# Transformer trunk with two attention mixers and two feed-forward blocks

A Trainium2 kernel in Tile, and a series of changes to it. Each change is traced through the code, then its result is given.

The kernel keeps 528 tokens of 1024 features in SBUF and runs `mixer_a`, `ffn(0)`, `mixer_b` and `ffn(1)`, with the weights and the activations they multiply held as high and low F32R tiles. In `ffn`, `norm` writes `x[0]`, the first token half, through `xf` tiles of tag `ah`, while `x[1]` comes from a `norm` call in the mixer before it, and the first projections are made plainly. From f = 2 on, `up_pair` forms two projections from seven block products, whose combined activations `TT` are prepared by `sums` in tiles of tags `ah` and `al`. The activated results `acts[f]` take one slot each of `ah` and `al`, eight slots per tag, until `down` reads them. Tile derives all semaphores and slot releases from the recorded accesses, while `defer`, `poll` and `flush` fix the order in which the code emits work.

## The inputs

The reference program's inputs, by name, type and shape:

~~~text
x: float32 [1, 512, 1024]
meta_tokens: float32 [16, 1024]
rel_table: float32 [32, 8]
ln_attn_g: float32 [2, 1024]
ln_ffn_g: float32 [2, 1024]
w_in_a: float32 [1, 1024, 2120]
w_o_a: float32 [1, 1024, 1024]
qn_a: float32 [1, 128]
kn_a: float32 [1, 128]
kv_norm_g: float32 [1024]
w_kv_b: float32 [1024, 2048]
kn_b: float32 [64]
w_q_b: float32 [1, 1024, 1024]
qn_b: float32 [1, 64]
lam_q1: float32 [1, 64]
lam_k1: float32 [1, 64]
lam_q2: float32 [1, 64]
lam_k2: float32 [1, 64]
subln_b: float32 [1, 128]
w_o_b: float32 [1, 1024, 1024]
w_up: float32 [2, 1024, 5632]
conv_w: float32 [2, 3, 5632]
conv_b: float32 [2, 5632]
w_down: float32 [2, 2816, 1024]
~~~

## The kernel

This version passes the check below. Parts that the changes do not touch are left out, as marked.

~~~python
import heapq
import math
import concourse.bass as bass
import concourse.tile as tile
from concourse import mybir
from concourse._compat import with_exitstack
from concourse.masks import make_identity
F32 = mybir.dt.float32
F32R = mybir.dt.float32r
AF = mybir.ActivationFunctionType
OP = mybir.AluOpType
PSUM = bass.MemoryType.PSUM
DRAM = bass.MemoryType.DRAM
D = 1024
KC = 8
T = 528
NM = 16
NB = 4
HN = (272, 256)
HO = (0, 272)
NF = 22
EPS = 1e-6
BIG = 1e30
SEL = -3e38
REL0 = 527
NREL = 655
LAM_INIT = 0.8 - 0.6 * math.exp(-0.3)
C_G = 0
C_QA, C_KA, C_QB, C_KB, C_SUB = 40, 41, 42, 43, 44
C_LAM = 45
C_CONV = C_LAM + 256
NPAR = C_CONV + 2 * 4 * 44
def rel_bucket(rel):
    n = abs(rel)
    b = n if n < 8 else 8 + sum(n >= e for e in (12, 16, 23, 32, 46, 64, 91))
    return b + (16 if rel > 0 else 0)
def key_chunk(c):
    return (0, NM) if c == 4 else (NM + 128 * c, 128)
def q_cols(i):
    return (0, NM) if i < 0 else (NM + 128 * i, 128)
def n_keys(i):
    return NM if i < 0 else 144 + 128 * i
class Banks:
    def __init__(self, pool, bufs):
        self.p, self.b = pool, bufs
    def tile(self, shape, dt, tag, name, bufs=None):
        return self.p.tile(shape, dt, tag=tag, name=name, bufs=self.b[tag])
class Weights:
    RAW = 3
    RING = {"w": 3, "s": 2}
    def __init__(self, nc, pool, par):
        self.nc, self.pool, self.par = nc, pool, par
        self.units, self.loads, self.raw, self.out = [], [], {}, {}
        self.loaded = self.scaled = self.ready = self.taken = self.freed = 0
        self.held = {"w": 0, "s": 0}
        self.sums, self.summed = {}, 0
        self.extra = None
    def add(self, src, n=8, m=128, g=None, lo="v", fold=None):
        self.units.append(("c", (len(self.loads),), n, m, lo))
        self.loads.append((src, n, m, g, fold))
    def add_pair(self, a, b):
        r = (len(self.loads), len(self.loads) + 1)
        for kind in ("G", "S12", "S34", "A22"):
            self.units.append((kind, r, 8, 128, "p" if kind == "A22" else "v"))
        for src in (a, b):
            self.loads.append((src, 8, 128, None, None))
    def load(self):
        src, n, m, g, fold = self.loads[self.loaded]
        raw = self.pool.tile([128, 8, 128], F32, tag="raw", name="raw", bufs=self.RAW)
        dst = raw[:, :n, :m]
        self.nc.sync.dma_start(dst if fold is None else dst.rearrange("p (a k) c -> p a k c", a=fold), src)
        self.raw[self.loaded] = raw
        self.loaded += 1
    def scale(self):
        src, n, m, g, fold = self.loads[self.scaled]
        if g is not None:
            r = self.raw[self.scaled][:, :n, :m]
            self.nc.gpsimd.tensor_tensor(r, r, self.par[:, g:g + n, None].to_broadcast([128, n, m]), op=OP.mult)
        self.scaled += 1
    def ring(self, kind):
        return "s" if kind in ("S12", "S34") else "w"
    def add_up(self):
        kind, rs = self.units[self.summed][:2]
        if self.ring(kind) == "s":
            g, v = (self.raw[r] for r in rs)
            t = self.extra.tile([128, 8, 128], F32, tag="S", name="S", bufs=2)
# ... lines 87 to 96 left out
    def can_add_up(self):
        if self.summed == len(self.units):
            return False
        kind, rs = self.units[self.summed][:2]
        if self.ring(kind) == "s":
            return self.extra is not None and rs[-1] < self.scaled and len(self.sums) < 2
        return True
    def split(self):
# ... lines 105 to 115 left out
        hi = pool.tile([128, 8, 128], F32R, tag=tag + "hi", name="hi", bufs=self.RING[ring])
        lt = pool.tile([128, 8, 128], F32R, tag=tag + "lo", name="lo", bufs=self.RING[ring])
# ... lines 118 to 135 left out
    def pump(self):
        while True:
            if self.loaded < min(len(self.loads), self.freed + self.RAW):
                self.load()
            elif self.scaled < self.loaded:
                self.scale()
            elif self.can_add_up():
                self.add_up()
            elif self.can_split():
                self.split()
            else:
                return
    def take(self):
        while self.ready <= self.taken:
            r = self.ready
            self.pump()
            assert self.ready > r, "no room for weights"
        w = self.out.pop(self.taken)
        self.taken += 1
        return w
    def done(self, ring="w"):
        self.held[ring] -= 1
        self.pump()
def mm_cost(n):
    return n / 2400 + 0.003
class Trunk:
    def __init__(self, ctx, tc, aps, out):
        self.ctx, self.tc, self.nc, self.a, self.out = ctx, tc, tc.nc, aps, out
        self.clock = 0.0
        self.later, self.seq = [], 0
        self.filler = None
        self.bg, self.rate, self.credit = None, 0.0, 0.0
    def pool(self, name, bufs=1, space=None):
        kw = {} if space is None else {"space": space}
        return self.tc.tile_pool(name=name, bufs=bufs, **kw)
    def pe(self, us):
        self.clock += us
        if self.bg is not None:
            self.credit += us * self.rate
    def defer(self, us, fn):
        self.seq += 1
        heapq.heappush(self.later, (self.clock + us, self.seq, fn))
    def poll(self):
        while self.later and self.later[0][0] <= self.clock:
            heapq.heappop(self.later)[2]()
        while self.bg is not None and self.credit > 0:
            self.step_bg()
    def step_bg(self):
        try:
            self.credit -= next(self.bg)
        except StopIteration:
            self.bg = None
    def flush(self):
        while self.later:
            heapq.heappop(self.later)[2]()
# ... lines 191 to 201 left out
    def drain(self):
        while self.filler is not None:
            c = self.clock
            self.fill(1e6)
            assert self.filler is None or self.clock > c, "filler is blocked"
    def run(self, gen):
        for _ in gen:
            self.poll()
# ... lines 210 to 219 left out
    def lin(self, x, evac, n=8, m=128, start=0, halves=(0, 1), w=None, kw=0, kx=0, done=True, tag="sp"):
        if w is None:
            w = self.wt.take()
        out = self.ps.tile([128, 1024], F32, tag=tag, name="lin")
# ... lines 224 to 230 left out
    def halves(self, name):
        return tuple(self.ps.tile([128, 512], F32, tag="one", name=name) for _ in range(2))
    def lin_many(self, x, jobs, s, n=8):
        for k in range(n):
            for out, w, m, start in jobs:
                self.mm(out, w, x, k, s, m=m, start=start, first=(k == 0), last=(k == n - 1))
            yield
    def setup(self):
# ... lines 239 to 244 left out
        P = self.P
        self.warm = P.tile([128, 2], F32, name="warm")
        nc.vector.memset(self.warm, 1.0)
        self.table(AF.Sqrt)
        ht = P.tile([128, KC, T], F32, name="ht")
# ... lines 250 to 252 left out
        par = self.par = P.tile([128, NPAR], F32, name="par")
# ... lines 254 to 264 left out
        self.ident = P.tile([128, 128], F32, name="ident")
        make_identity(nc, self.ident)
        self.ones = P.tile([128, 2], F32, name="ones")
        nc.vector.memset(self.ones, 1.0)
        self.ind = P.tile([128, 2], F32, name="ind")
# ... lines 270 to 272 left out
        self.eps = P.tile([128, 1], F32, name="eps")
        nc.vector.memset(self.eps, EPS)
        self.gs = P.tile([128, 3], F32, name="gs")
# ... lines 276 to 279 left out
        self.acc = [P.tile([128, HN[s]], F32, name=f"acc{s}") for s in range(2)]
        self.nlam = P.tile([128, 1], F32, name="nlam")
        self.mbias = P.tile([16, 8, 16], F32, name="mbias")
        self.nbias = self.DR.tile([8, 128, NREL], F32, name="nbias")
    def plan_weights(self):
# ... lines 285 to 293 left out
        for g in range(2):
            for j in range(4):
                add(wo[j][:, :, 4 * g:4 * g + 4, :], lo="p" if g == 0 else "v", fold=2)
        self.plan_ffn(0)
        for p in range(4):
            for src, j, g in self.project_order(p):
                add(a[src][j], g=C_G + 8 * g)
        for m in range(KC):
            add(a["w_o_b"][m][:, 0:6, :], n=6)
# ... lines 303 to 306 left out
    def project_order(self, p):
        return [("w_kv", p, 2), ("w_kv", 4 + p, 2), ("w_q", p, 3), ("w_q", 4 + p, 3),
                ("w_kv", 8 + 2 * p, 2), ("w_kv", 9 + 2 * p, 2)]
    PARTS = ((0, 6), (6, 12), (12, 17), (17, 22))
    PLAIN = 2
# ... lines 312 to 323 left out
    def table(self, func, after=None):
        src = self.warm[:, 0:1] if after is None else after
        self.nc.scalar.activation(self.warm[:src.shape[0], 1:2], src, func, scale=0.0)
    def lam(self, tmp):
        nc, par = self.nc, self.par
        lam = tmp.tile([128, 4], F32, name="lam")
        junk = tmp.tile([128, 64], F32, name="junk")
# ... lines 331 to 338 left out
    HALF_REL = ((0, 512), (512, NREL))
    def bias_table(self, ps, tmp):
        nc = self.nc
        b = ps.tile([128, 1024], F32, tag="sp", name="btab")
        for (c0, c1), oh in zip(self.HALF_REL, self.oh):
            row = tmp.tile([8, T], F32, tag="q", name="brow", bufs=16)
            n = c1 - c0
            nc.tensor.matmul(b[:8, c0:c0 + n], self.tab, oh[:, :n], start=True, stop=True)
            nc.vector.tensor_scalar(row[:, :n], b[:8, c0:c0 + n], -1.0, None, op0=OP.mult)
            nc.gpsimd.dma_start(self.nbias[:, :, c0:c1], row[:, None, :n].to_broadcast([8, 128, n]))
        self.pe(2.2)
        big = tmp.tile([64, 64], F32, name="big")
        nc.gpsimd.memset(big, BIG)
        nc.gpsimd.dma_start(
            bass.AP(tensor=self.nbias.tensor, offset=self.nbias.offset + 127 + 464,
                    ap=[[NREL - 1, 64], [128 * NREL, 8], [1, 64]]), big[:, None, :].to_broadcast([64, 8, 64]))
        nc.gpsimd.dma_start(
            self.mbias, bass.AP(tensor=self.nbias.tensor, offset=self.nbias.offset + 127 + 400,
                                ap=[[NREL - 1, 16], [128 * NREL, 8], [1, 16]]))
    def bias(self, pool, i, h, bufs):
# ... lines 359 to 361 left out
        t = pool.tile([128, T], F32, tag="nb", name="nb", bufs=bufs)
# ... lines 363 to 367 left out
    def xtile(self, s):
        n = HN[s] + 8 * s
        full = tuple(self.X.tile([128, 8, n], F32R, tag=f"x{w}{s}", name=f"x{w}{s}") for w in "hl")
        return tuple(t[:, :, 8 * s:] for t in full) + full
    def add_h(self, m, ps, s, start=0, whole=False):
        c0 = start if s == 0 else HO[1]
        c1 = T if s == 1 or whole else HN[0]
        self.nc.vector.tensor_tensor(self.h[m][:, c0:c1], ps[:, 240 + c0:240 + c1], self.h[m][:, c0:c1], op=OP.add)
    def norm_sum(self, tmp, s, m, start=0):
# ... lines 377 to 381 left out
        else:
            sq = tmp.tile([128, T], F32, tag=self.tm[0], name="nsq", bufs=self.tm[1])
            nc.scalar.activation(sq[:, :n], self.h[m][:, c0:c0 + n], AF.Square)
            nc.vector.tensor_tensor(acc, acc, sq[:, :n], op=OP.add)
    def norm(self, tmp, s, dst, g=None, start=0, gap=1.0):
        nc, ps = self.nc, self.ps
        c0, n = (start, HN[s] - start) if s == 0 else (HO[s], HN[s])
        nt = 2 if s == 1 else 4
        w = n // nt
        def stats():
            st = ps.tile([128, 512], F32, tag="one", name="st")
            for c in range(nt):
                nc.tensor.matmul(st[:w, 2 * c:2 * c + 2], self.acc[s][:, c * w:(c + 1) * w], self.ones,
                                 start=True, stop=True)
            r = tmp.tile([128, 16], F32, tag="nr", name="nr", bufs=2)
            nc.scalar.activation(r[:w, 0:2 * nt], st[:w, 0:2 * nt], AF.Sqrt, bias=self.eps[:w], scale=1.0 / D)
            nc.vector.reciprocal(r[:w, 8:8 + 2 * nt], r[:w, 0:2 * nt])
            self.pe(0.214 * nt)
            self.defer(0.5 * gap, lambda: apply(r))
        def apply(r):
            R = ps.tile([128, 512], F32, tag="one", name="R")
            for c in range(nt):
                nc.tensor.transpose(R[:, c * w:(c + 1) * w], r[:w, 8 + 2 * c:9 + 2 * c].to_broadcast([w, 128]),
                                    self.ident[:w, :w])
            self.pe(0.107 * nt)
            dst[s] = self.xtile(s)
            xh, xl = dst[s][:2]
            o = c0 - HO[s]
            for m in range(KC):
                xf = tmp.tile([128, T], F32, tag=self.xx[0], name="nxf", bufs=self.xx[1])
                hm = self.h[m][:, c0:c0 + n]
                if g is None:
                    nc.vector.tensor_tensor(xf[:, :n], hm, R[:, :n], op=OP.mult)
                else:
                    nc.vector.scalar_tensor_tensor(xf[:, :n], hm, self.par[:, g + m:g + m + 1], R[:, :n],
                                                   op0=OP.mult, op1=OP.mult)
                nc.scalar.copy(xh[:, m, o:o + n], xf[:, :n])
                eng = nc.vector if m % 3 == 0 else nc.gpsimd
                eng.tensor_tensor(xl[:, m, o:o + n], xf[:, :n], xh[:, m, o:o + n].bitcast(F32), op=OP.subtract)
        self.defer(gap, stats)
    def token_stats(self, sq, groups):
        st = self.ps.tile([128, 512], F32, tag="one", name="stk")
        rhs = self.ones if groups == 1 else self.ind
        for c in range(6):
            self.nc.tensor.matmul(st[:88, 2 * c:2 * c + 2], sq[:, 88 * c:88 * (c + 1)], rhs, start=True, stop=True)
        self.pe(6 * 0.214)
        return st
    def query_stats(self, sq, rhs, blocks=range(-1, NB)):
        st = self.ps.tile([128, 512], F32, tag="one", name="stq")
        for b in blocks:
            c0, n = q_cols(b)
            c = 2 * b if b >= 0 else 8
            self.nc.tensor.matmul(st[:n, c:c + 2], sq[:, c0:c0 + n], rhs, start=True, stop=True)
        self.pe(len(blocks) * 0.214)
        return st
    def replicate(self, tmp, r, groups):
        nc = self.nc
        R = self.ps.tile([128, 1024], F32, tag="sp", name="Rk")
        if groups > 1:
            w = 128 // groups
            ex = tmp.tile([128, 6, 128], F32, tag="ex", name="ex")
            nc.gpsimd.tensor_scalar(ex[:88].rearrange("p c (g w) -> p c g w", g=groups),
                                    r[:88, :, :, None].to_broadcast([88, 6, groups, w]), 1.0, 1.0,
                                    op0=OP.mult, op1=OP.mult)
# ... lines 446 to 450 left out
    def values(self, vp, vf, tag, dst, bufs=1):
        nc = self.nc
        vt = self.ps.tile([128, 1024], F32, tag="sp", name="vt")
# ... lines 454 to 457 left out
        vh = vp.tile([128, 5, 128], F32R, tag=tag + "h", name="vh", bufs=bufs)
        vl = vp.tile([128, 5, 128], F32R, tag=tag + "l", name="vl", bufs=bufs)
        for n, c0, c1 in ((128, 0, 4), (16, 4, 5)):
            v = vt[:n, 128 * c0:128 * c1].rearrange("p (c d) -> p c d", d=128)
            nc.scalar.copy(vh[:n, c0:c1], v)
            nc.vector.tensor_tensor(vl[:n, c0:c1], v, vh[:n, c0:c1].bitcast(F32), op=OP.subtract)
        dst.append((vh, vl))
    def mixer_a(self):
        nc, par = self.nc, self.par
        self.xx, self.tm = ("xx", 8), ("tm", 3)
        with self.pool("ap") as ap:
            A = {"ap": ap, "ps": self.ps, "x": [None, None]}
# ... lines 470 to 472 left out
    def start_a(self, A):
        nc, ap, ps, x = self.nc, A["ap"], A["ps"], A["x"]
        wt = self.wt
        self.tab = ap.tile([32, 8], F32, name="tab")
        nc.scalar.dma_start(self.tab, self.a["table"])
        self.oh = []
        for c0, c1 in self.HALF_REL:
            self.oh.append(ap.tile([32, T], F32, tag="q", name="oh", bufs=16))
            nc.scalar.dma_start(self.oh[-1][:, :c1 - c0], self.a["onehot"][:, c0:c1])
        for s in (1, 0):
            c0, n = HO[s], HN[s]
            sq = []
            for j in range(4):
                t = ap.tile([128, 2, 272], F32, tag="q", name="nsq", bufs=16)
                nc.scalar.activation(t[:, :, :n], self.hall[:, 2 * j:2 * j + 2, c0:c0 + n], AF.Square)
                sq.append(t)
            for a, b in ((0, 1), (2, 3), (0, 2)):
                nc.vector.tensor_tensor(sq[a][:, :, :n], sq[a][:, :, :n], sq[b][:, :, :n], op=OP.add)
            nc.vector.tensor_tensor(self.acc[s], sq[0][:, 0, :n], sq[0][:, 1, :n], op=OP.add)
            self.norm(ap, s, x, C_G)
            if s == 1:
                self.flush()
                wt.pump()
        jobs = [(ps.tile([128, 1024], F32, tag="sp", name="lin"), wt.take(), m, c)
                for m, c in ((72, 0), (128, NM))]
        jobs.append((self.halves("linh"), wt.take(), 128, NM))
        self.run(self.lin_many(x, jobs, 1))
        self.flush()
        self.run(self.lin_many(x, jobs, 0))
        kp, qp, qp1 = (j[0] for j in jobs)
        A["kst"] = kst = ap.tile([128, T], F32R, tag="q", name="kst", bufs=16)
        A["klst"] = klst = ap.tile([128, T], F32R, tag="q", name="klst", bufs=16)
        wi = ap.tile([128, T], F32, tag="q", name="wi", bufs=16)
# ... lines 506 to 508 left out
        for b in (0, 64):
            nc.vector.tensor_tensor(klst[b:b + 64], kp[0:64, 240:768], kst[0:64].bitcast(F32), op=OP.subtract)
        wt.done()
        A["wq"] = wq = ap.tile([128, 32], F32, name="wq")
        A["qi"] = qi = []
        def index_weights():
            t = ps.tile([128, 512], F32, tag="one", name="wt")
            for i in range(NB):
                nc.tensor.transpose(t[:, 8 * i:8 * i + 8], wi[64:72, NM + 128 * i:NM + 128 * (i + 1)],
                                    self.ident[64:72, 64:72])
            nc.vector.tensor_scalar(wq, t[:, 0:32], 8 ** -0.5, None, op0=OP.mult)
        def evac(p):
            for e in range(2):
                t = ap.tile([128, T], F32R, tag="q", name="qst", bufs=16)
# ... lines 523 to 540 left out
    def index_a(self, A):
# ... lines 542 to 545 left out
        def kv():
            for j in range(2):
                def evac(p):
                    src = p[:, 240:768]
                    kg = ap.tile([128, T], F32, tag="xx", name="kg", bufs=8)
                    sq = ap.tile([128, T], F32, tag="sq", name="sq", bufs=1)
# ... lines 552 to 554 left out
                def stats(kg, sq):
                    st = self.token_stats(sq, 1)
                    r = ap.tile([128, 24], F32, tag="rk", name="rk", bufs=2)
                    nc.scalar.activation(r[:88, 0:12], st[:88, 0:12], AF.Sqrt, bias=self.eps[:88], scale=1.0 / 128)
                    nc.vector.reciprocal(r[:88, 12:24], r[:88, 0:12])
                    self.defer(1.0, lambda: apply(kg, r))
                def apply(kg, r):
                    R = self.replicate(ap, r[:, 12:24].rearrange("p (c g) -> p c g", g=2), 1)
                    nc.vector.tensor_tensor(kg, kg, R, op=OP.mult)
                    kh = ap.tile([128, T], F32R, tag="kh", name="kh", bufs=2)
                    kl = ap.tile([128, T], F32R, tag="kl", name="kl", bufs=2)
# ... lines 566 to 569 left out
            for j in range(2):
                def evac(p, j=j):
                    vf = ap.tile([128, T], F32, tag="sq", name="vf", bufs=1)
                    nc.scalar.copy(vf, p[:, 240:768])
                    self.defer(1.0, lambda: self.values(ap, vf, f"v{j}", A["v"]))
# ... lines 575 to 578 left out
        for i in (3, 2, 1, 0):
            K = n_keys(i)
            W[i] = ap.tile([128, K], F32, name=f"W{i}")
            for h in range(8):
                a = 64 * (h % 2)
                r = ap.tile([128, T], F32, tag="xx", name="rl", bufs=8)
                q = qi[h][:, 128 * i:128 * (i + 1)]
                for k0, k1 in self.spans(K):
                    o = ps.tile([128, 512], F32, tag="one", name="is")[:, :k1 - k0]
# ... lines 588 to 604 left out
    def spans(K):
        return ((0, K),) if K <= 512 else ((0, 272), (272, K))
    GAP_INDEX = 0.66
    RATE_INDEX = 0.45
    RATE_Q = 0.75
    RATE_ATT = 0.35
    def select(self, A):
        nc, ap, W = self.nc, A["ap"], A["W"]
        for i in (3, 2, 1):
            K = n_keys(i)
            w = W[i][:, :K]
            for r in range(16):
                m8 = ap.tile([128, 8], F32, tag="m8", name="m8", bufs=2)
# ... lines 618 to 623 left out
        K = n_keys(0)
        w, v = W[0][64:128, :K], ap.tile([128, K], F32, name="V0")[64:128]
        nc.vector.tensor_scalar(v, w[:, ::-1], -1.0, None, op0=OP.mult)
        for r in range(2):
            m8 = ap.tile([128, 8], F32, tag="m8", name="m8", bufs=2)
# ... lines 629 to 634 left out
    def queries_a(self, A, g):
        nc, ap, ps = self.nc, A["ap"], A["ps"]
        rq = A["rq"][g] = ap.tile([128, 4, 40], F32, name=f"rq{g}")
        def evac(p, hh):
            src = p[:, 240:768]
            qh = ap.tile([128, T], F32R, tag="q", name="qh", bufs=16)
            ql = ap.tile([128, T], F32R, tag="q", name="ql", bufs=16)
            sq = ap.tile([128, T], F32, tag="sq", name="sq", bufs=1)
# ... lines 643 to 662 left out
    def attend_a(self, A):
# ... lines 664 to 668 left out
        og = [[tuple(ap.tile([128, 4, HN[s]], F32R, name=f"o{w}{s}") for w in "hl") for s in range(2)], None]
# ... lines 670 to 673 left out
        def load_bias(j):
            if j < len(jobs):
                g, i, hh = jobs[j]
                nb[j] = self.bias(ap, i, 4 * g + hh, 3)
        def stat(g, i, hh):
            nq = q_cols(i)[1]
            c = 8 * hh + 2 * i if i >= 0 else 32 + 2 * hh
            return [A["rq"][g][:nq, j, c:c + 1] for j in range(2)]
        def prep(j):
# ... lines 683 to 688 left out
            t = ap.tile([128, T], F32, tag="tm", name="tm", bufs=3)
# ... lines 690 to 700 left out
        def score(j):
# ... lines 702 to 707 left out
            xx = ap.tile([128, T], F32, tag="xx", name="xx", bufs=8)
            sm = ap.tile([128, 4], F32, tag="sm", name="sm", bufs=8)
# ... lines 710 to 712 left out
            for k0, k1 in self.spans(K):
                s = ps.tile([128, 512], F32, tag="one", name="sa")[:nq, :k1 - k0]
# ... lines 715 to 736 left out
            def need(s):
                return all((g, i) in finished for i in ((3, 2) if s else (-1, 1, 0)))
            def part(a, s):
                for m in (2 * a, 2 * a + 1):
                    def evac(p, m=m):
                        self.add_h(m, p, s)
                        if g == 1:
                            self.norm_sum(ap, s, m)
# ... lines 745 to 762 left out
        self.next_x = [None, None]
        self.after_h1 = lambda: self.norm(ap, 1, self.next_x, C_G + 8)
        for j in range(2):
            load_bias(j)
# ... lines 767 to 774 left out
        for u, (g, i) in enumerate(units):
# ... lines 776 to 780 left out
            pend = None
            if u + 1 < len(units) and units[u + 1][0] == 1 and g == 0:
                self.drain()
                self.filler = wo(0)
            if g == 1 and u == 5:
                og[1] = [tuple(self.X.tile([128, 8, HN[s]], F32R, tag=f"x{w}{s}", name=f"x{w}{s}") for w in "hl")
                         for s in range(2)]
            for t in range(max(nch + 1, 5)):
# ... lines 789 to 794 left out
                if pend is not None:
                    ci, c, nk, ph, pl = pend
                    if pv is None:
                        pv = ps.tile([128, 512], F32, tag="one", name="pv")
                    for p, (v, pp) in enumerate(((vh, ph), (vh, pl), (vl, ph))):
                        nc.tensor.matmul(pv[:, :4 * nq], v[:nk, c, :], pp[:nk, :, :nq],
                                         start=(ci == 0 and p == 0), stop=(ci == nch - 1 and p == 2))
                    self.pe(3 * mm_cost(4 * nq))
                    pend = None
                if t < nch:
                    c = chunks[t]
                    k0, nk = key_chunk(c)
                    pt = ps.tile([128, 4, 128], F32, tag="one", name="pt")
# ... lines 808 to 811 left out
                    ph = ap.tile([128, 4, 128], F32R, tag="ph", name="ph", bufs=2)
                    pl = ap.tile([128, 4, 128], F32R, tag="pl", name="pl", bufs=2)
                    nc.scalar.copy(ph[:nk, :, :nq], pt[:nk, :, :nq])
                    nc.vector.tensor_tensor(pl[:nk, :, :nq], pt[:nk, :, :nq], ph[:nk, :, :nq].bitcast(F32),
                                            op=OP.subtract)
                    pend = (t, c, nk, ph, pl)
                elif t == nch:
# ... lines 819 to 822 left out
                    nc.scalar.copy(oh, src)
                    nc.vector.tensor_tensor(ol, src, oh.bitcast(F32), op=OP.subtract)
                    finished.add((g, i))
                    if u == len(units) - 1:
                        j0 = 4 * u + 3
                        self.table(AF.Sqrt, P[j0][1][:, 2:3])
                self.fill(self.GAP_A)
            if g == 1 and i == 2:
                self.filler = self.chain(self.filler, wo(1))
        self.drain()
        self.flush()
    GAP_A = 0.85
    @staticmethod
    def chain(*gens):
        for g in gens:
            if g is not None:
                yield from g
    def ffn(self, l):
        nc, par, ps = self.nc, self.par, self.ps
        st0 = 0 if l == 0 else 12
        t0 = 0 if l == 0 else NM
        n = T - t0
        wt, x = self.wt, self.next_x
        cb = C_CONV + l * 176
        cnt = [0]
        self.xx, self.tm = ("ah", 8), ("c1", 2)
        mid = (st0 + T) // 2
        N = T - mid
        with self.pool("fp") as fp:
            acts, conv = {}, {}
            wt.extra = fp
            TT = [tuple(fp.tile([128, 4, 264], F32R, name=f"T{w}{j}") for w in "hl") for j in range(4)]
            def sums():
                for z in range(2):
                    nc.scalar.copy(x[1][2 + z][:, :, 0:8], x[0][2 + z][:, :, 264:272])
                def tile_(tag):
                    return fp.tile([128, T], F32, tag=tag, name="b", bufs=8)[:, :2 * N].rearrange(
                        "p (k c) -> p k c", k=2)
                for g in range(2):
                    b = {}
                    for r in range(2):
                        for c in range(2):
                            k = slice(4 * r + 2 * g, 4 * r + 2 * g + 2)
                            hi, lo = ((x[0][2 + z][:, k, st0:mid] if c == 0 else x[1][2 + z][:, k, mid - 264:264])
                                      for z in range(2))
                            t = b[r, c] = tile_("ah")
                            (nc.vector if c else nc.gpsimd).tensor_tensor(t, hi.bitcast(F32), lo.bitcast(F32), op=OP.add)
                    t = [tile_("al") for _ in range(4)]
                    terms = ((b[0, 1], b[0, 0]), (b[1, 1], t[0]), (b[1, 1], b[0, 1]), (b[1, 0], t[1]))
                    for j, (p, q) in enumerate(terms):
                        nc.vector.tensor_tensor(t[j], p, q, op=OP.subtract)
                        hi, lo = (TT[j][z][:, 2 * g:2 * g + 2, :N] for z in range(2))
                        nc.scalar.copy(hi, t[j])
                        nc.vector.tensor_tensor(lo, t[j], hi.bitcast(F32), op=OP.subtract)
            def product(w, wk, xs, xk, c0):
                out = ps.tile([128, 512], F32, tag="one", name="pr")[:, :N]
                for k in range(4):
                    for p, (wi, xi) in enumerate(((0, 0), (0, 1), (1, 0))):
                        nc.tensor.matmul(out, w[wi][:, wk + k, :], xs[xi][:, xk + k, c0:c0 + N],
                                         start=(k == 0 and p == 0), stop=(k == 3 and p == 2))
                    self.pe(3 * mm_cost(N))
                    self.poll()
                return out
            def up_pair(f):
                def small(name):
                    return fp.tile([128, 264], F32, tag="p", name=name, bufs=8)[:, :N]
                def add(out, p, q, eng=nc.vector):
                    eng.tensor_tensor(out, p, q, op=OP.add)
                x0, x1 = x[0][2:], x[1][2:]
                ug, uv = (fp.tile([128, T], F32, tag=t, name=t, bufs=1 + (t == "uv")) for t in ("ug", "uv"))
                G = wt.take()
                P1 = product(G, 0, x0, 0, st0)
                p1 = small("p1")
                nc.scalar.copy(p1, P1)
                P2 = product(G, 4, x0, 4, st0)
                wt.done()
                add(ug[:, st0:mid], P2, p1)
                S12 = wt.take()
                P5 = product(S12, 0, TT[0], 0, 0)
                p5 = small("p5")
                nc.scalar.copy(p5, P5)
                P6 = product(S12, 4, TT[1], 0, 0)
                wt.done("s")
                u2 = small("u2")
                add(u2, P6, p1)
                u4 = small("u4")
                add(u4, u2, p5, nc.gpsimd)
                S34 = wt.take()
                P7 = product(S34, 0, TT[2], 0, 0)
                u3 = small("u3")
                add(u3, P7, u2)
                add(uv[:, mid:T], u3, p5, nc.gpsimd)
                P3 = product(S34, 4, x1, 4, mid - 264)
                wt.done("s")
                add(ug[:, mid:T], P3, u4)
                evac(ug, f, 0, 0)
                A22 = wt.take()
                P4 = product(A22, 0, TT[3], 0, 0)
                wt.done()
                add(uv[:, st0:mid], P4, u3)
                evac(uv, f, 1, 0)
            def evac(u, f, e, off=240):
                j = f + NF * e
                w0, w1, w2, b = (par[:, cb + 44 * q + j:cb + 44 * q + j + 1] for q in range(4))
                t = fp.tile([128, T], F32, tag=f"c{e}", name=f"c{e}", bufs=2)
# ... lines 928 to 933 left out
                if e == 1:
# ... lines 935 to 937 left out
                    ah = fp.tile([128, T], F32R, tag="ah", name="ah", bufs=8)
                    al = fp.tile([128, T], F32R, tag="al", name="al", bufs=8)
                    nc.scalar.copy(ah[:, :n], c[:, :n])
                    nc.vector.tensor_tensor(al[:, :n], c[:, :n], ah[:, :n].bitcast(F32), op=OP.subtract)
                    acts[f] = (ah, al)
            self.norm(fp, 0, x, C_G + 8 * (1 if l == 0 else 4), st0)
            first = [(ps.tile([128, 1024], F32, tag="sp", name="lin"), wt.take(), 128, st0) for _ in range(2)]
            first.append((self.halves("linh"), wt.take(), 128, st0))
            wt.pump()
            self.run(self.lin_many(x, first, 1))
            self.flush()
            self.run(self.lin_many(x, first, 0))
            for j, (out, *_) in enumerate(first):
                if isinstance(out, tuple):
                    u = fp.tile([128, T], F32, tag="uv", name="u", bufs=2)
                    nc.scalar.copy(u[:, st0:272], out[0][:, st0:272])
                    nc.scalar.copy(u[:, 272:T], out[1][:, 0:256])
                    evac(u, j // 2, j % 2, 0)
# ... lines 956 to 958 left out
            def part(t, c0, c1, o):
                return t[c0 == 272][:, 0:c1 - c0] if isinstance(t, tuple) else t[:, o:o + c1 - c0]
            def block(t, w, f, k, cols, first, last):
                for p, (wi, ai) in enumerate(((0, 0), (0, 1), (1, 0))):
                    for c0, c1, o in cols:
                        nc.tensor.matmul(part(t, c0, c1, o), w[wi][:, k, :], acts[f][ai][:, c0:c1],
                                         start=(first and p == 0), stop=(last and p == 2))
                for c0, c1, o in cols:
                    self.pe(3 * mm_cost(c1 - c0))
                self.poll()
            cols = ((272, 528, 512), (0, 272, 240)) if l == 0 else ((0, 512, 0),)
            def add(t, m, cols, squares):
                for c0, c1, o in cols:
                    hv = self.h[m][:, t0 + c0:t0 + c1]
                    nc.vector.tensor_tensor(hv, part(t, c0, c1, o), hv, op=OP.add)
                    if squares:
                        self.norm_sum(fp, int(c0 == 272), m)
            def down(f0, f1):
                last = f1 == NF
                squares = last and l == 0
                nf = f1 - f0
                def new():
                    cnt[0] += 1
                    if cnt[0] % 2:
                        t = ps.tile([128, 1024], F32, tag="sp", name="dn")
                    elif l == 1:
                        t = ps.tile([128, 512], F32, tag="one", name="dn")
# ... lines 986 to 989 left out
                for grp in groups:
                    tw = [new() for _ in grp]
                    passes = [[c] for c in cols] if squares and grp == (6, 7) else [cols]
                    if grp == (6, 7) and l == 1:
                        for (t, w), m in zip(tw, grp):
                            for k in range(nf):
                                block(t, w, f0 + k, k, cols, k == 0, k == nf - 1)
                            finish(t, m)
                        continue
                    for ci, cc in enumerate(passes):
                        for k in range(nf):
                            for t, w in tw:
                                block(t, w, f0 + k, k, cc, k == 0, k == nf - 1)
                        for (t, w), m in zip(tw, grp):
                            add(t, m, cc, squares)
                            if l == 1 and last:
                                nc.sync.dma_start(self.out[m * 128:(m + 1) * 128, :], self.h[m][:, NM:T])
                            if ci == len(passes) - 1:
                                wt.done()
                        if squares and grp == (6, 7) and ci == 0:
                            self.norm(fp, 1, self.next_x)
            def finish(t, m):
                add(t, m, cols, False)
                nc.sync.dma_start(self.out[m * 128:(m + 1) * 128, :], self.h[m][:, NM:T])
                wt.done()
            if l == 0:
                self.next_x = [None, None]
            sums()
            for f in range(1, NF):
                if f >= self.PLAIN:
                    up_pair(f)
                for e in range(2 if f < self.PLAIN else 0):
                    if (f, e) != (1, 0):
                        self.run(self.lin(x, lambda u, f=f, e=e: evac(u, f, e), start=st0, tag="sp"))
                for f0, f1 in self.PARTS[:-1]:
                    if f == f1:
# ... lines 1026 to 1031 left out
    def mixer_b(self):
        self.xx, self.tm = ("xx", 4), ("tm", 2)
        with self.pool("bp") as bp:
            self.bp = bp
            self.norm(bp, 0, self.next_x)
            self.xb = self.next_x
            self.unit = -1
# ... lines 1039 to 1052 left out
    def project(self, p):
        nc, bp, par, x, r = self.nc, self.bp, self.par, self.xb, self.att[p]
        kg, sqs, st = {}, {}, {}
        rq = r["rq"] = bp.tile([128, 4, 20], F32, tag="rq", name="rq", bufs=2)
        rk = bp.tile([128, 3, 24], F32, tag="rk", name="rk", bufs=1)
        def evac_k(src, m):
            src = src[:, 240:768]
            kg[m] = bp.tile([128, T], F32, tag="kg", name="kg", bufs=2)
            sq = bp.tile([128, T], F32, tag="sq", name="sq", bufs=2)
# ... lines 1062 to 1064 left out
        def stats_k(m, sq):
            st = self.token_stats(sq, 2)
            nc.vector.tensor_copy(rk[:88, 0, 12 * m:12 * m + 12], st[:88, 0:12])
        def evac_q(src, m):
            src = src[:, 240:768]
            sq = bp.tile([128, T], F32, tag="sq", name="sq", bufs=2)
            for e in range(2):
                a, b = 64 * e, 64 - 64 * e
                t = bp.tile([128, T], F32R, tag="qst", name="qst", bufs=6)
# ... lines 1074 to 1077 left out
                nc.vector.scalar_tensor_tensor(t[b:b + 64], src[a:a + 64], gs, t[a:a + 64].bitcast(F32),
                                               op0=OP.mult, op1=OP.subtract)
                r["q", m, e] = t
            self.defer(1.5, lambda: stats_q(m, sq))
        def stats_q(m, sq):
            st = self.query_stats(sq, self.ind)
            nc.vector.tensor_copy(rq[:, 3, 8 * m:8 * m + 8], st[:, 0:8])
            nc.vector.tensor_copy(rq[:16, 3, 16 + 2 * m:18 + 2 * m], st[:16, 8:10])
            if m == 1:
                roots()
# ... lines 1088 to 1101 left out
        def apply_k(m):
            rr = rk[:, 2, 12 * m:12 * m + 12].rearrange("p (c g) -> p c g", g=2)
            R = self.replicate(bp, rr, 2)
            nc.vector.tensor_tensor(kg[m], kg[m], R, op=OP.mult)
            kl = bp.tile([128, T], F32R, tag="kl", name="kl", bufs=4)
            for e in range(2):
                a, b = 64 * e, 64 - 64 * e
                t = bp.tile([128, T], F32R, tag="kst", name="kst", bufs=6)
# ... lines 1110 to 1116 left out
        def evac_v(src, e):
            vf = bp.tile([128, T], F32, tag="sq", name="vf", bufs=2)
            nc.scalar.copy(vf, src[:, 240:768])
            self.defer(1.0, lambda: self.values(bp, vf, "v", r["v"], 3))
        if p == 0:
            w = [self.wt.take() for _ in range(2)]
            t = [self.ps.tile([128, 1024], F32, tag="sp", name="lin") for _ in range(2)]
# ... lines 1124 to 1141 left out
    UNITS = [(p, e, s) for p in range(4) for e in range(2) for s in (1, 0)]
    BLOCKS = ((1, 0, -1), (3, 2))
    JOBS = ([[(1, (0, 1))], [(0, (0, 1)), (-1, (0, 1))]], [[(3, (0,))], [(3, (1,))], [(2, (0, 1))]])
    CHUNKS = ((4, 0, 1), (4, 0, 1, 2, 3))
    def attend_b(self):
        nc, bp, ps = self.nc, self.bp, self.ps
        units = self.UNITS
        N = len(units)
# ... lines 1150 to 1152 left out
        def load_bias(u, i):
            p, e, s = units[u]
            if (u, i) not in nb:
                nb[u, i] = self.bias(bp, i, 2 * p + e, 3)
        def stat(u, i, m):
            p, e, s = units[u]
            nq = q_cols(i)[1]
            c = 8 * m + 2 * i + e if i >= 0 else 16 + 2 * m + e
            return [self.att[p]["rq"][:nq, j, c:c + 1] for j in range(2)]
        def prep(j):
# ... lines 1163 to 1172 left out
            t = bp.tile([128, T], F32, tag="tm", name="tm", bufs=2)
            nc.gpsimd.tensor_scalar(t[:nq, :K], nb[u, i], stat(u, i, m)[0], 1.0, op0=OP.mult, op1=OP.mult)
            tm[u, i, m] = t
        def scores(u, i, ms):
# ... lines 1177 to 1180 left out
            if (u, i) not in X:
                X[u, i] = ([], bp.tile([128, 12], F32, tag="sm", name="sm", bufs=6))
            xs, sm = X[u, i]
            both = len(ms) == 2 and 2 * K <= 512
            if both:
                tile_ = ps.tile([128, 512], F32, tag="one", name="sb")
            for m in ms:
# ... lines 1188 to 1190 left out
                if i < 0:
                    xx = bp.tile([128, NM], F32, tag="xm", name="xm", bufs=4)
                elif i < 2:
                    xx = bp.tile([128, 272], F32, tag="xs", name="xs", bufs=4)
                else:
                    xx = bp.tile([128, T], F32, tag="xx", name="xx", bufs=4)
# ... lines 1197 to 1199 left out
                for k0, k1 in self.spans(K):
                    if both:
                        o = tile_[:nq, K * m:K * (m + 1)]
                    else:
                        o = ps.tile([128, 512], F32, tag="one", name="sb")[:nq, :k1 - k0]
# ... lines 1205 to 1227 left out
        def open_pair(p):
# ... lines 1229 to 1233 left out
            r["ss"] = bp.tile([128, 4, 10], F32, tag="ss", name="ss", bufs=2)
            r["of"] = bp.tile([128, 2, T], F32, tag="of", name="of", bufs=4)
# ... lines 1236 to 1253 left out
        G = self.GAP_B
        for _ in stage(0):
            self.fill(G)
        for u, (p, e, s) in enumerate(units):
# ... lines 1258 to 1264 left out
            for t in range(len(chunks) + 1):
                next(nxt, None)
                self.fill(0.5 * G)
                if pend is not None:
                    c, ph, pl, q0 = pend
                    nk = key_chunk(c)[1]
                    if pv is None:
                        pv = ps.tile([128, 512], F32, tag="one", name="pv")
# ... lines 1273 to 1276 left out
                if t < len(chunks):
                    c = chunks[t]
                    k0, nk = key_chunk(c)
                    pt = ps.tile([128, 512], F32, tag="one", name="pt")
# ... lines 1281 to 1289 left out
                    ph = bp.tile([128, 272], F32R, tag="ph", name="ph", bufs=2)
                    pl = bp.tile([128, 272], F32R, tag="pl", name="pl", bufs=2)
# ... lines 1292 to 1300 left out
    GAP_B = 1.3
    LEAD_B = 10.0
    def finish_out(self, p, halves=(1, 0)):
        self.finish_sums(p, halves)
        self.finish_roots(p, halves)
    def finish_sums(self, p, halves=(1, 0)):
# ... lines 1307 to 1311 left out
        for e in range(2):
            sq = bp.tile([128, T], F32, tag="sq", name="sqo", bufs=2)
# ... lines 1314 to 1324 left out
    def finish_roots(self, p, halves=(1, 0)):
# ... lines 1326 to 1334 left out
        def scale(e, s):
            R = self.ps.tile([128, 512], F32, tag="one", name="Ro")
# ... lines 1337 to 1348 left out
    def split_out(self, p, halves=(1, 0)):
        nc = self.nc
        for s in halves:
            dst = self.y[s][0][:, 2 * p:2 * p + 2, :]
            src = self.att[p]["of"][:, :, HO[s]:HO[s] + HN[s]]
            nc.scalar.copy(dst, src)
            nc.gpsimd.tensor_tensor(self.y[s][1][:, 2 * p:2 * p + 2, :], src, dst.bitcast(F32), op=OP.subtract)
    def wait_out(self, p, n):
        while self.att[p].get("done", 0) < n:
            self.pe(0.2)
            yield
    def wo_first(self):
# ... lines 1361 to 1371 left out
        for m in range(KC):
            if m == self.HELD:
                while self.unit < 15:
                    yield False
                self.finish_out(3, (1,))
            yield from self.lin(self.y, lambda t, m=m: self.add_h(m, t, 0, 12, whole=True), n=6, start=12)
        yield from self.wait_out(3, 2)
        self.split_out(3, (1,))
        self.ws = [self.wt.take() for _ in range(2)]
        yield from self.wo_last(1)
        self.norm(self.bp, 1, self.next_x, C_G + 32)
    HELD = 5
    def wo_last(self, s):
        for m in range(KC):
            def evac(t, m=m):
                self.add_h(m, t, s, 12)
                self.norm_sum(self.bp, s, m, 12)
# ... lines 1389 to 1391 left out
def trunk_kernel(ctx, tc, aps, out):
    t = Trunk(ctx, tc, aps, out)
    t.setup()
    t.mixer_a()
    t.ffn(0)
    t.mixer_b()
    t.ffn(1)
def _layout(i):
    import numpy as np
    def f(name):
        return np.asarray(i[name])
    def tiles(w, kc, nt):
        return np.ascontiguousarray(w.reshape(kc, 128, nt, 128).transpose(2, 1, 0, 3))
    def cols(v):
        return v.reshape(-1, 128).T
# ... lines 1407 to 1431 left out
def kernel(**inputs):
    import numpy as np
    import concourse.bacc as _bacc
    from concourse.bass_utils import run_bass_kernel_spmd as _run
    arrays = _layout(inputs)
    nc = _bacc.Bacc("TRN2", target_bir_lowering=False, num_devices=1)
    aps = {k: nc.dram_tensor(k, v.shape, mybir.dt.from_np(v.dtype), kind="ExternalInput").ap()
           for k, v in arrays.items()}
    out = nc.dram_tensor("out_t", (D, 512), F32, kind="ExternalOutput").ap()
    with tile.TileContext(nc) as tc:
# ... lines 1442 to 1445 left out
~~~

## The check

Each version is built for the chip and then run in the instruction-level simulator with its race detector on. The run must end, and the outputs must be finite and agree with the reference within bounds. A version can fail by a data race (a PSUM bank conflict among them), a semaphore race, a deadlock, NaN or inf, wrong values, a read of memory that it has not written, or a refusal by the build. The simulator fills memory that was never written with NaN and refuses most reads of bytes that still belong to an earlier tile. Tile gives a tile its slot at its first write; tiles of one tag take their slots in the order in which the code first writes them, while other ready work may be reordered; a deadlock over slots is found when the kernel is built.

## Change 1, to the kernel above

~~~diff
--- before.py
+++ after.py
@@ -383,7 +383,7 @@
             sq = tmp.tile([128, T], F32, tag=self.tm[0], name="nsq", bufs=self.tm[1])
             nc.scalar.activation(sq[:, :n], self.h[m][:, c0:c0 + n], AF.Square)
             nc.vector.tensor_tensor(acc, acc, sq[:, :n], op=OP.add)
-    def norm(self, tmp, s, dst, g=None, start=0, gap=1.0):
+    def norm(self, tmp, s, dst, g=None, start=0, gap=1.0, keep=None):
         nc, ps = self.nc, self.ps
         c0, n = (start, HN[s] - start) if s == 0 else (HO[s], HN[s])
         nt = 2 if s == 1 else 4
@@ -415,8 +415,10 @@
                 else:
                     nc.vector.scalar_tensor_tensor(xf[:, :n], hm, self.par[:, g + m:g + m + 1], R[:, :n],
                                                    op0=OP.mult, op1=OP.mult)
+                if keep is not None:
+                    keep.append(xf)
                 nc.scalar.copy(xh[:, m, o:o + n], xf[:, :n])
-                eng = nc.vector if m % 3 == 0 else nc.gpsimd
+                eng = nc.vector if m % 3 == 0 and keep is None else nc.gpsimd
                 eng.tensor_tensor(xl[:, m, o:o + n], xf[:, :n], xh[:, m, o:o + n].bitcast(F32), op=OP.subtract)
         self.defer(gap, stats)
     def token_stats(self, sq, groups):
@@ -852,25 +854,32 @@
             acts, conv = {}, {}
             wt.extra = fp
             TT = [tuple(fp.tile([128, 4, 264], F32R, name=f"T{w}{j}") for w in "hl") for j in range(4)]
+            B, xf = {}, []
+            def pair_tile(name):
+                return fp.tile([128, T], F32, tag="al", name=name, bufs=8)[:, :2 * N].rearrange("p (k c) -> p k c", k=2)
+            def join(c0, c1, o0):
+                for g in range(2):
+                    for r in range(2):
+                        if (g, r) not in B:
+                            B[g, r] = pair_tile("b")
+                        k = slice(4 * r + 2 * g, 4 * r + 2 * g + 2)
+                        hi, lo = (x[1][2 + z][:, k, c0:c1].bitcast(F32) for z in range(2))
+                        nc.gpsimd.tensor_tensor(B[g, r][:, :, o0:o0 + c1 - c0], hi, lo, op=OP.add)
             def sums():
                 for z in range(2):
                     nc.scalar.copy(x[1][2 + z][:, :, 0:8], x[0][2 + z][:, :, 264:272])
-                def tile_(tag):
-                    return fp.tile([128, T], F32, tag=tag, name="b", bufs=8)[:, :2 * N].rearrange(
-                        "p (k c) -> p k c", k=2)
+                join(mid - 264, 8, 0)
+                def sub(out, p, q):
+                    nc.vector.tensor_tensor(out, p, q, op=OP.subtract)
                 for g in range(2):
-                    b = {}
-                    for r in range(2):
-                        for c in range(2):
-                            k = slice(4 * r + 2 * g, 4 * r + 2 * g + 2)
-                            hi, lo = ((x[0][2 + z][:, k, st0:mid] if c == 0 else x[1][2 + z][:, k, mid - 264:264])
-                                      for z in range(2))
-                            t = b[r, c] = tile_("ah")
-                            (nc.vector if c else nc.gpsimd).tensor_tensor(t, hi.bitcast(F32), lo.bitcast(F32), op=OP.add)
-                    t = [tile_("al") for _ in range(4)]
-                    terms = ((b[0, 1], b[0, 0]), (b[1, 1], t[0]), (b[1, 1], b[0, 1]), (b[1, 0], t[1]))
-                    for j, (p, q) in enumerate(terms):
-                        nc.vector.tensor_tensor(t[j], p, q, op=OP.subtract)
+                    t = [pair_tile("t") for _ in range(4)]
+                    for kk in range(2):
+                        sub(t[0][:, kk], B[g, 0][:, kk], xf[2 * g + kk][:, :N])
+                    sub(t[1], B[g, 1], t[0])
+                    for kk in range(2):
+                        sub(t[3][:, kk], xf[4 + 2 * g + kk][:, :N], t[1][:, kk])
+                    sub(t[2], B[g, 1], B[g, 0])
+                    for j in range(4):
                         hi, lo = (TT[j][z][:, 2 * g:2 * g + 2, :N] for z in range(2))
                         nc.scalar.copy(hi, t[j])
                         nc.vector.tensor_tensor(lo, t[j], hi.bitcast(F32), op=OP.subtract)
@@ -940,12 +949,13 @@
                     nc.scalar.copy(ah[:, :n], c[:, :n])
                     nc.vector.tensor_tensor(al[:, :n], c[:, :n], ah[:, :n].bitcast(F32), op=OP.subtract)
                     acts[f] = (ah, al)
-            self.norm(fp, 0, x, C_G + 8 * (1 if l == 0 else 4), st0)
+            self.norm(fp, 0, x, C_G + 8 * (1 if l == 0 else 4), st0, keep=xf)
             first = [(ps.tile([128, 1024], F32, tag="sp", name="lin"), wt.take(), 128, st0) for _ in range(2)]
             first.append((self.halves("linh"), wt.take(), 128, st0))
             wt.pump()
             self.run(self.lin_many(x, first, 1))
             self.flush()
+            join(8, 264, 272 - mid)
             self.run(self.lin_many(x, first, 0))
             for j, (out, *_) in enumerate(first):
                 if isinstance(out, tuple):
~~~

The change keeps the eight `xf` tiles of `norm`, makes `sums` subtract from them and from joined tiles `B`, and moves that norm's `xl` subtractions to GpSimd. Two things are to be checked: whether every tile of tag `ah` and `al` gets a slot while `xf` and `B` await their reads in `sums`, and whether the two `join` calls fill all N columns of `B` that `sums` reads.

In `ffn`, `self.xx` is `("ah", 8)`, so the eight `xf` tiles of `norm` fill all eight `ah` slots. `sums` reads `xf[2 * g + kk]` and `xf[4 + 2 * g + kk]`, which cover indices 0 to 7, so none is released before those subtractions. `sums()` stands after the loop over `first`, where job 1 makes `acts[0]`.

There `nc.scalar.copy(ah[:, :n], c[:, :n])` needs a ninth `ah` slot. The subtractions that would release one write `t`, of tag `al`. `B` holds only four `al` slots, but first writes of a tag keep code order, and the `al` tile of `acts[0]` precedes `t`. That `al` is computed from `ah`. So `ah` waits for `xf`, `xf` for `t`, `t` for `al`, and `al` for `ah`.

`join(8, 264, 272 - mid)` writes 256 columns from offset 8 (`mid` = 264) or 2 (`mid` = 270), and `join(mid - 264, 8, 0)` writes the first 8 or 2. That makes N = 264 or 258, so `B` is whole, yet the build cannot get past the slot circle.

Verdict: it deadlocks.

Result: the version deadlocked.

~~~text
DeadlockException: Deadlock detected!
Tile ah_3650 (needed by I-3652, InstTensorCopy from kernel.py::949) is waiting for a slot of tag 'ah' (without tag= or offset=, a tile's tag is its name) of pool 'fp' (bufs=8); all of that tag's slots are held by nxf_3477, nxf_3481, nxf_3485, nxf_3489, nxf_3493, nxf_3497, nxf_3501, nxf_3505.
Tile hi_3851 (needed by I-3853, InstTensorCopy from kernel.py::118) is waiting for a slot of tag 'shi' of pool 'fp' (bufs=2); all of that tag's slots are held by hi_3658, hi_3662.
Tile hi_3924 (needed by I-3926, InstTensorCopy from kernel.py::118) is waiting for a slot of tag 'hi' (without tag= or offset=, a tile's tag is its name) of pool 'weights' (bufs=3); all of that tag's slots are held by hi_3681, hi_3788, hi_3900.
[cut]
~~~

## Change 2, to the kernel above

This one passes the check and is taken as given; some later changes start from it.

~~~diff
--- before.py
+++ after.py
@@ -383,7 +383,7 @@
             sq = tmp.tile([128, T], F32, tag=self.tm[0], name="nsq", bufs=self.tm[1])
             nc.scalar.activation(sq[:, :n], self.h[m][:, c0:c0 + n], AF.Square)
             nc.vector.tensor_tensor(acc, acc, sq[:, :n], op=OP.add)
-    def norm(self, tmp, s, dst, g=None, start=0, gap=1.0):
+    def norm(self, tmp, s, dst, g=None, start=0, gap=1.0, keep=None):
         nc, ps = self.nc, self.ps
         c0, n = (start, HN[s] - start) if s == 0 else (HO[s], HN[s])
         nt = 2 if s == 1 else 4
@@ -852,6 +852,17 @@
             acts, conv = {}, {}
             wt.extra = fp
             TT = [tuple(fp.tile([128, 4, 264], F32R, name=f"T{w}{j}") for w in "hl") for j in range(4)]
+            B, xf = {}, []
+            def pair_tile(name):
+                return fp.tile([128, T], F32, tag="al", name=name, bufs=8)[:, :2 * N].rearrange("p (k c) -> p k c", k=2)
+            def join(c0, c1, o0):
+                for g in range(2):
+                    for r in range(2):
+                        if (g, r) not in B:
+                            B[g, r] = pair_tile("b")
+                        k = slice(4 * r + 2 * g, 4 * r + 2 * g + 2)
+                        hi, lo = (x[1][2 + z][:, k, c0:c1].bitcast(F32) for z in range(2))
+                        nc.gpsimd.tensor_tensor(B[g, r][:, :, o0:o0 + c1 - c0], hi, lo, op=OP.add)
             def sums():
                 for z in range(2):
                     nc.scalar.copy(x[1][2 + z][:, :, 0:8], x[0][2 + z][:, :, 264:272])
@@ -946,7 +957,9 @@
             wt.pump()
             self.run(self.lin_many(x, first, 1))
             self.flush()
+            join(8, 264, 272 - mid)
             self.run(self.lin_many(x, first, 0))
+            sums()
             for j, (out, *_) in enumerate(first):
                 if isinstance(out, tuple):
                     u = fp.tile([128, T], F32, tag="uv", name="u", bufs=2)
~~~

## Change 3, on top of change 2

~~~diff
--- before.py
+++ after.py
@@ -415,8 +415,10 @@
                 else:
                     nc.vector.scalar_tensor_tensor(xf[:, :n], hm, self.par[:, g + m:g + m + 1], R[:, :n],
                                                    op0=OP.mult, op1=OP.mult)
+                if keep is not None:
+                    keep.append(xf)
                 nc.scalar.copy(xh[:, m, o:o + n], xf[:, :n])
-                eng = nc.vector if m % 3 == 0 else nc.gpsimd
+                eng = nc.vector if m % 3 == 0 and keep is None else nc.gpsimd
                 eng.tensor_tensor(xl[:, m, o:o + n], xf[:, :n], xh[:, m, o:o + n].bitcast(F32), op=OP.subtract)
         self.defer(gap, stats)
     def token_stats(self, sq, groups):
@@ -866,22 +868,18 @@
             def sums():
                 for z in range(2):
                     nc.scalar.copy(x[1][2 + z][:, :, 0:8], x[0][2 + z][:, :, 264:272])
-                def tile_(tag):
-                    return fp.tile([128, T], F32, tag=tag, name="b", bufs=8)[:, :2 * N].rearrange(
-                        "p (k c) -> p k c", k=2)
+                join(mid - 264, 8, 0)
+                def sub(out, p, q):
+                    nc.vector.tensor_tensor(out, p, q, op=OP.subtract)
                 for g in range(2):
-                    b = {}
-                    for r in range(2):
-                        for c in range(2):
-                            k = slice(4 * r + 2 * g, 4 * r + 2 * g + 2)
-                            hi, lo = ((x[0][2 + z][:, k, st0:mid] if c == 0 else x[1][2 + z][:, k, mid - 264:264])
-                                      for z in range(2))
-                            t = b[r, c] = tile_("ah")
-                            (nc.vector if c else nc.gpsimd).tensor_tensor(t, hi.bitcast(F32), lo.bitcast(F32), op=OP.add)
-                    t = [tile_("al") for _ in range(4)]
-                    terms = ((b[0, 1], b[0, 0]), (b[1, 1], t[0]), (b[1, 1], b[0, 1]), (b[1, 0], t[1]))
-                    for j, (p, q) in enumerate(terms):
-                        nc.vector.tensor_tensor(t[j], p, q, op=OP.subtract)
+                    t = [pair_tile("t") for _ in range(4)]
+                    for kk in range(2):
+                        sub(t[0][:, kk], B[g, 0][:, kk], xf[2 * g + kk][:, :N])
+                    sub(t[1], B[g, 1], t[0])
+                    for kk in range(2):
+                        sub(t[3][:, kk], xf[4 + 2 * g + kk][:, :N], t[1][:, kk])
+                    sub(t[2], B[g, 1], B[g, 0])
+                    for j in range(4):
                         hi, lo = (TT[j][z][:, 2 * g:2 * g + 2, :N] for z in range(2))
                         nc.scalar.copy(hi, t[j])
                         nc.vector.tensor_tensor(lo, t[j], hi.bitcast(F32), op=OP.subtract)
@@ -951,7 +949,7 @@
                     nc.scalar.copy(ah[:, :n], c[:, :n])
                     nc.vector.tensor_tensor(al[:, :n], c[:, :n], ah[:, :n].bitcast(F32), op=OP.subtract)
                     acts[f] = (ah, al)
-            self.norm(fp, 0, x, C_G + 8 * (1 if l == 0 else 4), st0)
+            self.norm(fp, 0, x, C_G + 8 * (1 if l == 0 else 4), st0, keep=xf)
             first = [(ps.tile([128, 1024], F32, tag="sp", name="lin"), wt.take(), 128, st0) for _ in range(2)]
             first.append((self.halves("linh"), wt.take(), 128, st0))
             wt.pump()
@@ -1027,7 +1025,6 @@
                 wt.done()
             if l == 0:
                 self.next_x = [None, None]
-            sums()
             for f in range(1, NF):
                 if f >= self.PLAIN:
                     up_pair(f)
~~~

The change makes `sums` work from kept `xf` tiles and the joined tiles `B`, keeps only its earlier call, and gives that norm's `xl` subtractions to GpSimd. Two things are to be checked: whether the last reads of `xf` precede in code order the `ah` tile of `acts[0]`, and whether the columns of `xf` and `B` match those of `x[0]` and `x[1]` they replace.

`norm` fills the eight `ah` slots with `xf`, and by the end of `self.flush()` it has run in full, so the list holds eight entries before `sums`. `sums()` stands directly after `self.run(self.lin_many(x, first, 0))` and before the loop over `first` that makes `acts[0]`. Its subtractions are the last reads of `xf`, so all eight slots are released by code that precedes the `ah` of `acts[0]`. In `al`, four `B` and the four `t` of g = 0 make eight. The four `t` of g = 1 reuse slots whose readers, the `t` splits and the `B[0, r]` subtractions, stand earlier. No circle forms.

Column j of `xf` is token `st0` + j, and `xf[...][:, :N]` ends at `mid`, the range `x[0][2 + z][:, k, st0:mid]` covered. N is 264 of 272 written columns, or 258 of 260. `join(mid - 264, 8, 0)` follows the halo copy and fills 8 or 2 columns, and the earlier `join` fills the other 256. The four differences equal the old `terms`, and `TT` is complete before `up_pair`.

Verdict: it passes the check.

Result: the version passed the check.

## Change 4, on top of change 2

~~~diff
--- before.py
+++ after.py
@@ -415,8 +415,10 @@
                 else:
                     nc.vector.scalar_tensor_tensor(xf[:, :n], hm, self.par[:, g + m:g + m + 1], R[:, :n],
                                                    op0=OP.mult, op1=OP.mult)
+                if keep is not None:
+                    keep.append(xf)
                 nc.scalar.copy(xh[:, m, o:o + n], xf[:, :n])
-                eng = nc.vector if m % 3 == 0 else nc.gpsimd
+                eng = nc.vector if m % 2 == 0 else nc.gpsimd
                 eng.tensor_tensor(xl[:, m, o:o + n], xf[:, :n], xh[:, m, o:o + n].bitcast(F32), op=OP.subtract)
         self.defer(gap, stats)
     def token_stats(self, sq, groups):
@@ -957,9 +959,7 @@
             wt.pump()
             self.run(self.lin_many(x, first, 1))
             self.flush()
-            join(8, 264, 272 - mid)
             self.run(self.lin_many(x, first, 0))
-            sums()
             for j, (out, *_) in enumerate(first):
                 if isinstance(out, tuple):
                     u = fp.tile([128, T], F32, tag="uv", name="u", bufs=2)
@@ -1451,7 +1451,7 @@
     aps = {k: nc.dram_tensor(k, v.shape, mybir.dt.from_np(v.dtype), kind="ExternalInput").ap()
            for k, v in arrays.items()}
     out = nc.dram_tensor("out_t", (D, 512), F32, kind="ExternalOutput").ap()
-    with tile.TileContext(nc) as tc:
+    with tile.TileContext(nc, schedule_with_timeline_sim=True) as tc:
         trunk_kernel(tc, aps, out)
     r = _run(nc, [arrays], core_ids=[0])
     return np.ascontiguousarray(np.asarray(r.results[0]["out_t"]).T)[None]
~~~

The change lets `norm` append to `keep`, alternates its `xl` subtractions between Vector and GpSimd, drops the early `join` and `sums` calls, and schedules with `schedule_with_timeline_sim=True`. Two things are to be checked: whether the slots of each tag can still be granted under the order that scheduling option produces, and whether the remaining `sums` call writes `TT` before `up_pair` reads it.

The call `self.norm(fp, 0, x, C_G + 8 * (1 if l == 0 else 4), st0)` passes no `keep`, so the append never runs and the `xl` subtraction is the last reader of each `xf`, on either engine. Tag `ah` sees eight `xf`, then `acts[0]`, then four `b` per `g`. Tag `al` sees `acts[0]`, then four `t` per `g`. At most 1 + 4 tiles of a tag are still needed, out of eight slots, and older ones are read only by earlier code.

First writes of a tag keep code order, so whether a slot is free for a tile depends only on how many earlier tiles of that tag have been released. That condition stays true once met. Taking another ready instruction first therefore cannot block a tile that would otherwise be granted, and the scheduling option closes no circle.

The remaining `sums()` stands before `for f in range(1, NF):`, and `up_pair` starts at f = 2. `sums` writes hi and lo of four `TT` pairs, rows `2 * g:2 * g + 2`, columns `:N`. `product` reads rows 0 to 3 of those columns, and the recorded read-after-write dependence orders it under any schedule.

Verdict: it passes the check.

Result: the version passed the check.

## Change 5, on top of change 4

~~~diff
--- before.py
+++ after.py
@@ -418,7 +418,7 @@
                 if keep is not None:
                     keep.append(xf)
                 nc.scalar.copy(xh[:, m, o:o + n], xf[:, :n])
-                eng = nc.vector if m % 2 == 0 else nc.gpsimd
+                eng = nc.vector if m % 3 == 0 and keep is None else nc.gpsimd
                 eng.tensor_tensor(xl[:, m, o:o + n], xf[:, :n], xh[:, m, o:o + n].bitcast(F32), op=OP.subtract)
         self.defer(gap, stats)
     def token_stats(self, sq, groups):
@@ -953,13 +953,15 @@
                     nc.scalar.copy(ah[:, :n], c[:, :n])
                     nc.vector.tensor_tensor(al[:, :n], c[:, :n], ah[:, :n].bitcast(F32), op=OP.subtract)
                     acts[f] = (ah, al)
-            self.norm(fp, 0, x, C_G + 8 * (1 if l == 0 else 4), st0)
+            self.norm(fp, 0, x, C_G + 8 * (1 if l == 0 else 4), st0, keep=xf)
             first = [(ps.tile([128, 1024], F32, tag="sp", name="lin"), wt.take(), 128, st0) for _ in range(2)]
             first.append((self.halves("linh"), wt.take(), 128, st0))
             wt.pump()
             self.run(self.lin_many(x, first, 1))
             self.flush()
+            join(8, 264, 272 - mid)
             self.run(self.lin_many(x, first, 0))
+            sums()
             for j, (out, *_) in enumerate(first):
                 if isinstance(out, tuple):
                     u = fp.tile([128, T], F32, tag="uv", name="u", bufs=2)
@@ -1027,7 +1029,6 @@
                 wt.done()
             if l == 0:
                 self.next_x = [None, None]
-            sums()
             for f in range(1, NF):
                 if f >= self.PLAIN:
                     up_pair(f)
@@ -1451,7 +1452,7 @@
     aps = {k: nc.dram_tensor(k, v.shape, mybir.dt.from_np(v.dtype), kind="ExternalInput").ap()
            for k, v in arrays.items()}
     out = nc.dram_tensor("out_t", (D, 512), F32, kind="ExternalOutput").ap()
-    with tile.TileContext(nc, schedule_with_timeline_sim=True) as tc:
+    with tile.TileContext(nc) as tc:
         trunk_kernel(tc, aps, out)
     r = _run(nc, [arrays], core_ids=[0])
     return np.ascontiguousarray(np.asarray(r.results[0]["out_t"]).T)[None]
~~~

The change passes `keep=xf`, runs `join` and `sums` around the first projections in place of the later `sums`, moves that norm's `xl` subtractions to GpSimd, and drops the timeline scheduling option. Two things are to be checked: whether the listed `xf` tiles free their `ah` slots for the `b` tiles of `sums`, and whether `x[0]` and `x[1]` are complete where the earlier `sums` reads them.

`keep.append(xf)` stores a Python reference and issues no instruction. The last accesses to an `xf` tile are `nc.scalar.copy(xh[:, m, o:o + n], xf[:, :n])` and the `xl` subtraction, both inside `norm`, while `sums` here reads `x[0]` and `x[1]`. So all eight `ah` slots are released by code before the early `sums`, which needs four `b` per `g`. In `al`, the four `B` tiles have no reader and are released after the `join` write, leaving room for four `t` per `g`. `acts[0]` comes later and takes one slot of each.

`self.flush()` pops `self.later` until it is empty, so by its end `stats` and then `apply` have run and `x[0]` holds columns `st0` to 272. `lin_many(x, first, 1)` has already used `x[1]`. `sums` copies columns 264:272 of `x[0]` into 0:8 of `x[1]`, then reads `st0:mid` and `mid - 264:264`, all written. It fills rows 0 to 3 of every `TT` tile, in two passes of two, before `up_pair` first runs at f = 2. GpSimd's `xl` subtractions give the same differences.

Verdict: it passes the check.

Result: the version passed the check.

## Change 6, on top of change 3

~~~diff
--- before.py
+++ after.py
@@ -1025,6 +1025,7 @@
                 wt.done()
             if l == 0:
                 self.next_x = [None, None]
+            sums()
             for f in range(1, NF):
                 if f >= self.PLAIN:
                     up_pair(f)
~~~

The change adds a second call of `sums` just before the loop over `f`, after the tiles of `acts[0]` have been made. Two things are to be checked: whether the `ah` tile of `acts[0]` can get a slot given the reads of `xf` in both calls, and whether `B` still holds its joined columns when the second call rewrites and reads it.

The eight `xf` tiles of `norm` fill the eight `ah` slots. Both `sums` calls subtract with `xf[2 * g + kk]` and `xf[4 + 2 * g + kk]`, indices 0 to 7, so each `xf` is held until the second call has read it. Between the calls the loop over `first` makes `acts[0]`, whose `nc.scalar.copy(ah[:, :n], c[:, :n])` needs a ninth `ah` slot.

The second call's reads of `xf` write new `t` tiles of tag `al`. First writes of a tag keep code order, so those `t` come after the `al` tile of `acts[0]`. That tile is written by a subtraction that reads `ah`. The circle is shut: `ah` waits for an `xf` release, that release for the second call's `t`, `t` for the `al` of `acts[0]`, and that `al` for `ah`.

`B` keeps its four `al` slots, because the second call reads it. `join(mid - 264, 8, 0)` rewrites its first 8 or 2 columns with the same sums, and the other 256 stay. `B` would be right, but the build stops at the slot circle.

Verdict: it deadlocks.

Result: the version deadlocked.

~~~text
DeadlockException: Deadlock detected!
Tile ah_3692 (needed by I-3694, InstTensorCopy from kernel.py::949) is waiting for a slot of tag 'ah' (without tag= or offset=, a tile's tag is its name) of pool 'fp' (bufs=8); all of that tag's slots are held by nxf_3477, nxf_3481, nxf_3485, nxf_3489, nxf_3493, nxf_3497, nxf_3501, nxf_3505.
Tile hi_3893 (needed by I-3895, InstTensorCopy from kernel.py::118) is waiting for a slot of tag 'shi' of pool 'fp' (bufs=2); all of that tag's slots are held by hi_3700, hi_3704.
Tile hi_3966 (needed by I-3968, InstTensorCopy from kernel.py::118) is waiting for a slot of tag 'hi' (without tag= or offset=, a tile's tag is its name) of pool 'weights' (bufs=3); all of that tag's slots are held by hi_3723, hi_3830, hi_3942.
[cut]
~~~

## Change 7, on top of change 3

~~~diff
--- before.py
+++ after.py
@@ -418,7 +418,7 @@
                 if keep is not None:
                     keep.append(xf)
                 nc.scalar.copy(xh[:, m, o:o + n], xf[:, :n])
-                eng = nc.vector if m % 3 == 0 and keep is None else nc.gpsimd
+                eng = nc.vector if m % 2 == 0 else nc.gpsimd
                 eng.tensor_tensor(xl[:, m, o:o + n], xf[:, :n], xh[:, m, o:o + n].bitcast(F32), op=OP.subtract)
         self.defer(gap, stats)
     def token_stats(self, sq, groups):
@@ -870,7 +870,7 @@
                     nc.scalar.copy(x[1][2 + z][:, :, 0:8], x[0][2 + z][:, :, 264:272])
                 join(mid - 264, 8, 0)
                 def sub(out, p, q):
-                    nc.vector.tensor_tensor(out, p, q, op=OP.subtract)
+                    nc.gpsimd.tensor_tensor(out, p, q, op=OP.subtract)
                 for g in range(2):
                     t = [pair_tile("t") for _ in range(4)]
                     for kk in range(2):
@@ -1025,6 +1025,7 @@
                 wt.done()
             if l == 0:
                 self.next_x = [None, None]
+            sums()
             for f in range(1, NF):
                 if f >= self.PLAIN:
                     up_pair(f)
@@ -1448,7 +1449,7 @@
     aps = {k: nc.dram_tensor(k, v.shape, mybir.dt.from_np(v.dtype), kind="ExternalInput").ap()
            for k, v in arrays.items()}
     out = nc.dram_tensor("out_t", (D, 512), F32, kind="ExternalOutput").ap()
-    with tile.TileContext(nc) as tc:
+    with tile.TileContext(nc, schedule_with_timeline_sim=True) as tc:
         trunk_kernel(tc, aps, out)
     r = _run(nc, [arrays], core_ids=[0])
     return np.ascontiguousarray(np.asarray(r.results[0]["out_t"]).T)[None]
~~~

The change alternates `xl` subtractions between Vector and GpSimd, moves `sub` in `sums` to GpSimd, adds a later second `sums` call, and sets `schedule_with_timeline_sim=True`. Two things are to be checked: whether GpSimd's operands in `sub` all lie in SBUF and are ordered after their writers, and whether `acts[0]` can get `ah` and `al` slots given both calls' reads of `xf` and `B`.

`sub` in `sums` works on `t` and `B`, made by `pair_tile` from `fp.tile` with tag `al`, and on `xf`, made from the same pool with tag `ah`. All are SBUF tiles. The Trainium skill's GPSIMD Engine Reference says that GpSimd has no PSUM access, and no PSUM operand occurs here. `xf` is written in `norm`, `B` by `join`, `t[0]` before `t[1]`, and recorded dependences order each read after its writer. This place holds.

The eight `xf` fill the eight `ah` slots, and the added `sums()` reads all of them after the loop over `first`. In that loop `acts[0]` needs one `ah`, hence a released `xf`. Release needs the second call's subtractions, which first write `t` in `al`. By code order within the tag, `t` follows the `al` of `acts[0]`, and that tile is computed from `ah`. So `ah` waits for `xf`, `xf` for `t`, `t` for `al`, and `al` for `ah`. The four `al` slots kept by `B` leave room, but order blocks `t`. Neither GpSimd nor `schedule_with_timeline_sim=True` helps, because no member of the circle ever becomes ready.

Verdict: it deadlocks.

Result: the version deadlocked.

~~~text
DeadlockException: Deadlock detected!
Tile ah_3692 (needed by I-3694, InstTensorCopy from kernel.py::949) is waiting for a slot of tag 'ah' (without tag= or offset=, a tile's tag is its name) of pool 'fp' (bufs=8); all of that tag's slots are held by nxf_3477, nxf_3481, nxf_3485, nxf_3489, nxf_3493, nxf_3497, nxf_3501, nxf_3505.
Tile hi_3966 (needed by I-3968, InstTensorCopy from kernel.py::118) is waiting for a slot of tag 'hi' (without tag= or offset=, a tile's tag is its name) of pool 'weights' (bufs=3); all of that tag's slots are held by hi_3723, hi_3830, hi_3942.
Tile hi_3893 (needed by I-3895, InstTensorCopy from kernel.py::118) is waiting for a slot of tag 'shi' of pool 'fp' (bufs=2); all of that tag's slots are held by hi_3700, hi_3704.
[cut]
~~~
